# Conditioned trunk layer with HGRN, S5, convolution, gating and MLP

A Trainium2 kernel in Tile, and a series of changes to it. Each change is traced through the code, then its result is given.

The kernel walks five token blocks, one of 256 context tokens and four of 512 latent tokens. Pass 1 normalises and modulates each block, runs split hi/lo matmuls for the gates, and feeds `hgrn_local`, a generator that builds within-chunk scores level by level for head pairs. S5, convolution and gated-MLP paths write their shares of `mixD`, which `mix_out` reads back ahead of the MLP phases. The matrix engine writes PSUM tiles, the scalar and vector engines evacuate them, GpSimd shares elementwise work, and most loads and stores go out on the sync queue. Order comes from tracked accesses to tiles and from slot counts per tag in pools stacked on the left and right sides of SBUF.

## The inputs

The reference program's inputs, by name, type and shape:

~~~text
x_prompt: float32 [1, 256, 1024]
x_sample: float32 [1, 2048, 1024]
state_hgrn: float32 [1, 1, 2, 4, 64, 64]
state_s5_re: float32 [1, 1, 2, 16, 64]
state_s5_im: float32 [1, 1, 2, 16, 64]
c: float32 [1, 1024]
c_ctx: float32 [1024]
norm1_g: float32 [1, 1024]
norm2_g: float32 [1, 1024]
ada_w: float32 [1, 1024, 6144]
ada_b: float32 [1, 6144]
w_in: float32 [1, 1024, 2560]
conv_w: float32 [1, 31, 256]
conv_b: float32 [1, 256]
conv_ln_g: float32 [1, 256]
conv_ln_b: float32 [1, 256]
gmlp_norm_g: float32 [1, 256]
gmlp_ws: float32 [1, 4, 128, 128]
gmlp_bs: float32 [1, 4, 128]
hgrn_lb_logits: float32 [2, 1, 256]
hgrn_norm_g: float32 [1, 256]
s5_a_re: float32 [1, 2, 16, 64]
s5_a_im: float32 [1, 2, 16, 64]
s5_log_dt: float32 [1, 2, 16]
s5_b_re: float32 [1, 2, 16, 64, 16]
s5_b_im: float32 [1, 2, 16, 64, 16]
s5_c_re: float32 [1, 2, 16, 16, 64]
s5_c_im: float32 [1, 2, 16, 16, 64]
s5_d: float32 [1, 256]
s5_glu_w: float32 [1, 256, 256]
s5_glu_b: float32 [1, 256]
w_out: float32 [1, 1024, 1024]
mlp_w1: float32 [1, 1024, 4096]
mlp_w2: float32 [1, 4096, 1024]
final_norm_g: float32 [1024]
~~~

## The kernel

This version passes the check below. Parts that the changes do not touch are left out, as marked.

~~~python
import math
from contextlib import ExitStack
import numpy as np
import concourse.bass as bass
import concourse.tile as tile
from concourse import mybir
from concourse._compat import with_exitstack
F32 = mybir.dt.float32
F32R = mybir.dt.float32r
I32 = mybir.dt.int32
AF = mybir.ActivationFunctionType
ALU = mybir.AluOpType
AX = mybir.AxisListType
PSUM = bass.MemoryType.PSUM
DRAM = bass.MemoryType.DRAM
D_MODEL = 1024
GW = 256
GRID_W = 64
EPS = 1e-6
F_MIN = 1e-30
CONV_K = 31
PAD = 15
HEADS = 4
DK = 64
S5G = 16
S5L = 8
CTX = 256
LAT = 2048
TOK = CTX + LAT
JC = CTX // S5L
JL = LAT // S5L
J = JC + JL
CH = 128
NCH = TOK // CH
TWO_PI = 2.0 * math.pi
BLOCKS = [(0, 256, 0)] + [(256 + 512 * i, 512, 1) for i in range(4)]
DEFER = (1, 3)
AHEAD = 2
X0 = 3132
ROT = ((0, 1, 2, 3), (0, 1))
P1_ORDER = [1, 2, 3, 4, 0]
class Carve:
    def __init__(self, tile_):
        self.t, self.end, self.tags, self.n = tile_, 0, {}, {}
    def tile(self, shape, dt, tag, name, bufs=1):
        size = int(np.prod(shape[1:]))
        if tag not in self.tags:
            self.tags[tag] = (self.end, size)
            self.end += size * bufs
        at, most = self.tags[tag]
        i = self.n[tag] = (self.n.get(tag, -1) + 1) % bufs
        assert size <= most and self.end <= self.t.shape[1]
        v = self.t[:, at + i * most:at + i * most + size]
        if len(shape) > 2:
            v = v.rearrange("p (a b) -> p a b", a=shape[1])
        return v
@with_exitstack
def trunk_kernel(ctx, tc, I, O):
    nc = tc.nc
    V, A, G, PE, SP = nc.vector, nc.scalar, nc.gpsimd, nc.tensor, nc.sync
    dram = ctx.enter_context(tc.tile_pool(name="dram", bufs=1, space=DRAM))
    cst = ctx.enter_context(tc.tile_pool(name="cst", bufs=1))
    wts = ctx.enter_context(tc.tile_pool(name="wts", bufs=1))
    act = ctx.enter_context(tc.tile_pool(name="act", bufs=1))
    psums = {}
    uid = [0]
    def nm(s):
        uid[0] += 1
        return f"{s}_{uid[0]}"
    def pg():
        return psums["g"].tile([128, 512], F32, tag="pg", name=nm("pg"))
    def pa():
        return psums["a"].tile([128, 512], F32, tag="pa", name=nm("pa"))
    def pb():
        return psums["b"].tile([128, 512], F32, tag="pb", name=nm("pb"))
    def pdd():
        return psums["d"].tile([128, 512], F32, tag="pd", name=nm("pd"))
    def psc():
        return psums["s"].tile([128, 1024], F32, tag="ps", name=nm("psc"))
    def f32(ap):
        return ap.bitcast(F32)
    def const(name, shape, src, dt=F32, pool=None, q=None):
        t = (pool or cst).tile(shape, dt, tag=name, name=name)
        (q or SP).dma_start(t, src)
        return t
    s5p = cst.tile([128, 3, 16], F32, tag="s5p", name="s5p")
# ... lines 87 to 93 left out
    ones = cst.tile([128, 128], F32, tag="ones", name="ones")
    V.memset(ones, 1.0)
    hones = cst.tile([128, 128], F32, tag="hones", name="hones")
# ... lines 97 to 99 left out
    hind = cst.tile([128, 2], F32, tag="hind", name="hind")
    V.tensor_copy(hind, hones[:, 0:128:64])
    epsb = cst.tile([128, 1], F32, tag="epsb", name="epsb")
    V.memset(epsb, EPS)
    lb = cst.tile([128, 4], F32, tag="lb", name="lb")
    omlb = cst.tile([128, 4], F32, tag="omlb", name="omlb")
    lbt = cst.tile([128, 4], F32, tag="lbt", name="lbt")
# ... lines 107 to 114 left out
    def wtile():
        return wts.tile([128, 2, 1024], F32R, tag="whl", name=nm("whl"), bufs=4)
    def split_unit(raw, pool_only, w=1024, every=3, t=None):
        t = t or wtile()
        hi, lo = t[:, 0, :], t[:, 1, :]
        A.activation(hi[:, :w], raw[:, :w], AF.Copy)
        nlo[0] += 1
        if pool_only or nlo[0] % every == 0:
            for h_ in (slice(0, 512), slice(512, w)):
                G.tensor_tensor(lo[:, h_], raw[:, h_], f32(hi[:, h_]), ALU.subtract)
        else:
            V.tensor_tensor(lo[:, :w], raw[:, :w], f32(hi[:, :w]), ALU.subtract)
        return hi, lo
    def load_unit(src, pool_only=True, every=3):
        raw = wts.tile([128, 1024], F32, tag="wraw", name=nm("wraw"), bufs=3)
        SP.dma_start(raw, src)
        return split_unit(raw, pool_only, every=every)
    kept = {}
    def kept_unit(name, i, pool_only=True, every=3, keep=True):
        t = wtile()
        if (name, i) in kept:
            SP.dma_start(f32(t), f32(kept[name, i]))
            return t[:, 0, :], t[:, 1, :]
        raw = wts.tile([128, 1024], F32, tag="wraw", name=nm("wraw"), bufs=3)
        SP.dma_start(raw, I[name][i])
        split_unit(raw, pool_only, every=every, t=t)
        kept[name, i] = dt_(f"{name}_hl{i}", [128, 2, 1024], F32R)
        SP.dma_start(f32(kept[name, i]), f32(t))
        return t[:, 0, :], t[:, 1, :]
    def gemm_cm(ps, n, unit, hs, ts=None):
        ts = ts or slice(0, n)
        hi, lo = unit
        for k in range(8):
# ... lines 148 to 152 left out
    csil = cst.tile([128, 8, 2], F32, tag="csil", name="csil")
    A.activation(csil, cond, AF.Sigmoid)
    V.tensor_tensor(csil, csil, cond, ALU.mult)
    adaT = cst.tile([128, 48, 2], F32, tag="adaT", name="adaT")
    gs1 = cst.tile([128, 2, 8], F32, tag="gs1", name="gs1")
    gs2 = cst.tile([128, 2, 8], F32, tag="gs2", name="gs2")
    def dt_(name, shape, dt=F32):
        return dram.tile(shape, dt, tag=name, name=name)
    NB = len(BLOCKS)
# ... lines 162 to 172 left out
    def xblock(pool, b, bufs=1, w=None, halves=1, engs=None, pos=False):
        t0, n, _ = BLOCKS[b]
        x8 = pool.tile([128, 8, w or n], F32, tag="x8", name=nm("x8"), bufs=bufs)
        for h_ in range(halves):
            ks = slice(h_ * 8 // halves, (h_ + 1) * 8 // halves)
            SP.dma_start(x8[:, ks, :n], I["xT"][:, t0:t0 + n].rearrange("(k p) t -> p k t", p=128)[:, ks])
            if pos and h_ == 0:
                SP.dma_start(posr, I["pos_r"])
                SP.dma_start(posc, I["pos_c"])
        if b > 0:
            r0 = (t0 - CTX) // GRID_W
            nr = n // GRID_W
            for k in range(8):
                v = x8[:, k, :n].rearrange("p (r c) -> p r c", c=GRID_W)
                if k < 4:
                    p_ = posr[:, k, r0:r0 + nr].unsqueeze(2).to_broadcast([128, nr, GRID_W])
                else:
                    p_ = posc[:, k - 4, :].unsqueeze(1).to_broadcast([128, nr, GRID_W])
                (engs or (G, V))[k % len(engs or (G, V))].tensor_tensor(v, v, p_, ALU.add)
        return x8
    def rms_rstd(pool, x8, n, eng=None, ps=None, cols=False):
        acc = None
        for k in range(8):
            sq = pool.tile([128, x8.shape[2]], F32, tag="sq", name=nm("sq"), bufs=2)
            A.activation(sq[:, :n], x8[:, k, :n], AF.Square)
            if acc is None:
                acc = sq
            else:
                (eng or G).tensor_tensor(acc[:, :n], acc[:, :n], sq[:, :n], ALU.add)
        ps = ps or pa()
        if cols:
            return rstd_cols(acc, n, 1.0 / D_MODEL, ps)
        PE.matmul(ps[:, :n], ones, acc[:, :n], start=True, stop=True)
        return rstd_of(ps, n, 1.0 / D_MODEL)
    def rstd_sums(sq, n, ps, heads=1):
        ind = hind if heads > 1 else ones[:, 0:1]
        for i in range(n // 128):
            PE.matmul(ps[:, i * heads:(i + 1) * heads], sq[:, i * 128:(i + 1) * 128], ind, start=True, stop=True)
    def rstd_rows(n, scale, ps, heads=1, in_place=False, sums=None):
        m = n // 128
        r = act.tile([128, 8], F32, tag="rcol", name=nm("rcol"), bufs=2)[:, :m * heads]
# ... lines 214 to 222 left out
        rstd = act.tile([128, 512], F32, tag="rstd", name=nm("rstd"), bufs=2)
        A.activation(rstd[:, :n], ps[:, :n], AF.Copy)
        return rstd
    def rstd_cols(sq, n, scale, ps, heads=1, in_place=False):
        rstd_sums(sq, n, ps, heads=heads)
        return rstd_rows(n, scale, ps, heads, in_place)
    def rstd_of(ps, n, scale, in_place=False):
        A.activation(ps[:, :n], ps[:, :n], AF.Sqrt, bias=epsb, scale=scale)
        rstd = ps if in_place else act.tile([128, 512], F32, tag="rstd", name=nm("rstd"), bufs=2)
        V.reciprocal(rstd[:, :n], ps[:, :n])
        return rstd
    def hl(pool, w=512):
        hi = pool.tile([128, w], F32R, tag="hi", name=nm("hi"))
        lo = pool.tile([128, w], F32R, tag="lo", name=nm("lo"))
        return hi, lo
    def modulate1(pool, hpool, x8, n, rstd, gain, shift, k, w=512, t=None):
        if t is None:
            t = pool.tile([128, w], F32, tag="hm", name=nm("hm"), bufs=2)
# ... lines 241 to 245 left out
    def modulate(pool, hpool, x8, n, rstd, gain, shift, w=512, hms=None):
        return [modulate1(pool, hpool, x8, n, rstd, gain, shift, k, w, hms and hms[k % 2]) for k in range(8)]
    rt8 = cst.tile([128, 16], F32, tag="rt8", name="rt8")
    def s5_pack(pk):
        cut = lambda o, k: pk[:, 16 * o:16 * o + 16 * k]
        pw = {q: (cut(2 + i, 1), cut(3 + i, 1)) for i, q in ((0, 1), (2, 2), (4, 4))}
        pb = [cut(8 + 16 * i, 16).rearrange("p (g n) -> p g n", g=16) for i in range(2)]
        pc = [cut(40 + 16 * i, 16).rearrange("p (g n) -> p g n", g=16) for i in range(2)]
        return cut(0, 1), cut(1, 1), pw, pb, pc
    def cmul(eng, o, a, b, tmp):
        eng.tensor_tensor(o[0], a[0], b[0], ALU.mult)
        eng.tensor_tensor(tmp, a[1], b[1], ALU.mult)
        eng.tensor_tensor(o[0], o[0], tmp, ALU.subtract)
        eng.tensor_tensor(o[1], a[0], b[1], ALU.mult)
        eng.tensor_tensor(tmp, a[1], b[0], ALU.mult)
        eng.tensor_tensor(o[1], o[1], tmp, ALU.add)
    def s5_small(sp):
        def sm(tag, shape=(128, 16)):
            return sp.tile(list(shape), F32, tag=tag, name=nm(tag))
# ... lines 265 to 267 left out
        def tt(o, a, b, op):
            V.tensor_tensor(o, a, b, op)
# ... lines 270 to 288 left out
        MAGIC = 12582912.0
# ... lines 290 to 299 left out
        def sincos(si, co, cm1, r):
            A.activation(si, r, AF.Sin)
            A.activation(cm1, r, AF.Sin, scale=0.5)
            V.scalar_tensor_tensor(cm1, cm1, -2.0, cm1, ALU.mult, ALU.mult)
            V.tensor_scalar(co, cm1, 1.0, None, ALU.add)
# ... lines 305 to 330 left out
        def csq(o, a):
            tt(o[0], a[0], a[0], ALU.mult)
            tt(t1, a[1], a[1], ALU.mult)
            tt(o[0], o[0], t1, ALU.subtract)
            V.scalar_tensor_tensor(o[1], a[0], 2.0, a[1], ALU.mult, ALU.mult)
# ... lines 336 to 355 left out
    def s5_tables(sp, scr, small):
        def sm(tag, shape=(128, 16)):
            return sp.tile(list(shape), F32, tag=tag, name=nm(tag))
# ... lines 359 to 383 left out
        def cm(o, a, br, bi, g_, n):
            t = [sm(x, (128, 512))[:, :2 * g_ * n].rearrange("p (r g n) -> p r g n", r=2, n=n) for x in ("tA", "tB")]
            for t_, b_ in zip(t, (br, bi)):
                V.tensor_tensor(t_, a, b_.unsqueeze(1).unsqueeze(3).to_broadcast([128, 2, g_, n]), ALU.mult)
            V.tensor_tensor(o[:, 0], t[0][:, 0], t[1][:, 1], ALU.subtract)
            V.tensor_tensor(o[:, 1], t[0][:, 1], t[1][:, 0], ALU.add)
        for q in range(4):
# ... lines 391 to 403 left out
            for ri in range(2):
# ... lines 405 to 407 left out
                ps = psums["t" if q < 2 else "u"].tile([128, 512], F32, tag="pt", name=nm("pt"))
# ... lines 409 to 426 left out
            ps = psums["t" if q < 2 else "u"].tile([128, 512], F32, tag="pt", name=nm("pt"))
# ... lines 428 to 438 left out
    def s5_kernels():
        for s in range(8):
            SP.dma_start(tabD[:, 16 * s:16 * s + 16, 0:128].rearrange("g c f -> c g f"),
                         kdD[:, :, 7 - s:15 - s, :].rearrange("c g d o -> c g (d o)"))
    def ada_late(ap_):
        c32 = cond32(ap_)
        for q in range(16):
            aws = []
            for r in range(2):
                aw = ap_.tile([128, 4, 256], F32, tag="awt", name=nm("awt"), bufs=2)
                SP.dma_start(aw, I["ada_w1"][q, :, 4 * r:4 * r + 4, :])
                aws.append(aw)
            ada_unit(pb(), aws, c32, ap_, slice(16 + 2 * q, 18 + 2 * q))
            if q == 11:
                for c in range(2):
                    V.scalar_tensor_tensor(gs2[:, c, :], adaT[:, 32:40, c], 1.0, n2g, ALU.add, ALU.mult)
            yield
    tot = cst.tile([128, 4, NCH], F32, tag="tot", name="tot")
    def pass1_save(b, hs):
        n = BLOCKS[b][1]
        if b != P1_ORDER[-1]:
            for k in range(8):
                SP.dma_start(f32(hD[b][0, :, k, :]), f32(hs[k][0][:, :n]))
                SP.dma_start(f32(hD[b][1, :, k, :]), f32(hs[k][1][:, :n]))
    def pass1_h(b, xp, hp, pre):
        t0, n, c = BLOCKS[b]
        x8, rstd = pre
        hs = modulate(xp, hp, x8, n, rstd, gs1[:, c, :], adaT[:, 0:8, c])
        pass1_save(b, hs)
        return hs
    def pass1_x(b, xp):
        x8 = xblock(xp, b, w=512, halves=4)
        return x8, rms_rstd(xp, x8, BLOCKS[b][1], V)
    def gemm_tm(ps, w, xs, wh, wl, first, last):
        xh, xl = xs
        PE.matmul(ps[:, :w], xh, wh, start=first, stop=False)
        PE.matmul(ps[:, :w], xl, wh, start=False, stop=False)
        PE.matmul(ps[:, :w], xh, wl, start=False, stop=last)
    def t_out(b, i, ps, vt, p1):
        A.activation(vt[:, i, :], ps[:, 0:256], AF.Copy)
        st = p1.tile([128, 256], F32, tag="st", name=nm("st"), bufs=2)
# ... lines 480 to 483 left out
    def vt_tile(p1):
        return p1.tile([128, 4, 256], F32, tag="vt", name=nm("vt"), bufs=2)
    def q_out(b, ps, p1):
        n = BLOCKS[b][1]
        qn = p1.tile([128, 512], F32, tag="qn", name=nm("qn"))
        A.activation(qn[:, :n], ps[:, :n], AF.Sigmoid)
        V.tensor_tensor(qn[:, :n], ps[:, :n], qn[:, :n], ALU.mult)
        return qn
    def f_tile(p1):
        return p1.tile([128, 1024], F32, tag="f", name=nm("f"), bufs=2)
    def f_out(b, h, ps, f):
        n = BLOCKS[b][1]
        v = f[:, (h % 2) * n:(h % 2 + 1) * n]
        A.activation(v, ps[:, :n], AF.Sigmoid)
        A.activation(v, v, AF.Identity, bias=lb[:, h:h + 1], scale=omlb[:, h:h + 1])
    def pass1_t(b, hs, p1):
        us = [kept_unit("w_p1t", i) for i in range(4)]
        vt = vt_tile(p1)
        for i in range(BLOCKS[b][1] // CH):
            ps = pg()
            for k in range(8):
                wh, wl = (x[:, (k % 2) * 512:(k % 2) * 512 + 512] for x in us[k // 2])
                gemm_tm(ps, 512, [x[:, i * 128:(i + 1) * 128] for x in hs[k]], wh, wl, k == 0, k == 7)
            t_out(b, i, ps, vt, p1)
        return vt
    def pass1_g(b, pair, hs, p1):
        n = BLOCKS[b][1]
        ps = pg()
        gemm_cm(ps, n, kept_unit("w_p1c", 3 * pair), hs)
        qn = q_out(b, ps, p1)
        f = f_tile(p1)
        for hh in range(2):
            ps = pg()
            gemm_cm(ps, n, kept_unit("w_p1c", 3 * pair + 1 + hh), hs)
            f_out(b, 2 * pair + hh, ps, f)
        return qn, f
    def cond32(rpool):
        c32 = rpool.tile([128, 8, 32], F32, tag="c32", name=nm("c32"))
        G.memset(c32, 0.0)
        G.tensor_copy(c32[:, :, 0:2], csil)
        return c32
    def ada_unit(pt, aws, c32, rpool, blocks):
        for r in range(2):
            for j in range(4):
                PE.matmul(pt[32 * j:32 * j + 32, 0:256], c32[:, 4 * r + j, :], aws[r][:, j, :],
                          start=r == 0, stop=r == 1)
        row = rpool.tile([128, 256], F32, tag="row", name=nm("row"))
        A.activation(row, pt[:, 0:256], AF.Copy)
        for j in range(2):
            PE.matmul(pt[:, 256 + 2 * j:258 + 2 * j], row[:, j * 128:(j + 1) * 128], sel, start=True, stop=True)
        V.tensor_tensor(adaT[:, blocks, :], pt[:, 256:260].rearrange("p (j c) -> p j c", j=2),
                        adab[:, blocks].unsqueeze(2).to_broadcast([128, 2, 2]), ALU.add)
    def first_block(b, adap, xp, hp, p1):
        t0, n, c = BLOCKS[b]
        m = n // CH
        w = 512 + 2 * 128
        def load(k):
            aw = adap.tile([128, 8, 256], F32, tag="aw", name=nm("aw"), bufs=2)
            SP.dma_start(aw, I["ada_w0"][k])
            raw = wts.tile([128, 1024], F32, tag="wraw", name=nm("wraw"), bufs=3)
            SP.dma_start(raw[:, 0:512], I["w_p1t"][k // 2][:, (k % 2) * 512:(k % 2) * 512 + 512])
            SP.dma_start(raw[:, 512:w].rearrange("p (u f) -> p u f", u=2),
                         I["w_p1c"][0:2, :, k * 128:(k + 1) * 128].rearrange("u p f -> p u f"))
            return aw, raw
        c32 = cond32(adap)
        x8 = xblock(xp, b, w=512, halves=4, engs=(V, G, V), pos=True)
        loads = [load(k) for k in range(4)]
        yield
        ps = pg()
        for k in range(0, 8, 2):
            sq = [xp.tile([128, 512], F32, tag=tag, name=nm("sq"), bufs=2) for tag in ("sq", "hm")]
            for i in range(2):
                A.activation(sq[i][:, :n], x8[:, k + i, :n], AF.Square)
            V.tensor_tensor(sq[0][:, :n], sq[0][:, :n], sq[1][:, :n], ALU.add)
            PE.matmul(ps[:, :n], ones, sq[0][:, :n], start=k == 0, stop=k == 6)
        rstd = rstd_of(ps, n, 1.0 / D_MODEL)
        yield
        pts, pcs = None, None
        hs, ws_ = [], []
        def ready(k):
            aw, raw = loads[k]
            ada_unit(pa(), (aw[:, 0:4], aw[:, 4:8]), c32, adap, slice(k, k + 9, 8))
            V.scalar_tensor_tensor(gs1[:, :, k], adaT[:, 8 + k, :], 1.0, n1g[:, k:k + 1].to_broadcast([128, 2]),
                                   ALU.add, ALU.mult)
            hs.append(modulate1(xp, hp, x8, n, rstd, gs1[:, c, :], adaT[:, 0:8, c], k))
            ws_.append(split_unit(raw, True, w))
        ready(0)
        for k in range(8):
            if k < 7:
                ready(k + 1)
            hi, lo = ws_[k]
            if k == 0:
                pts = [psums["w"].tile([128, 512], F32, tag="pw", name=nm("pw")) for _ in range(m - 1)] + [pg()]
                pcs = [pg(), pg()]
            for i in range(m):
                gemm_tm(pts[i], 512, [x[:, i * 128:(i + 1) * 128] for x in hs[k]], hi[:, 0:512], lo[:, 0:512],
                        k == 0, k == 7)
            for i in range(2):
                ws = slice(512 + 128 * i, 640 + 128 * i)
                PE.matmul(pcs[i][:, :n], hi[:, ws], hs[k][0][:, :n], start=k == 0, stop=False)
                PE.matmul(pcs[i][:, :n], hi[:, ws], hs[k][1][:, :n], start=False, stop=False)
                PE.matmul(pcs[i][:, :n], lo[:, ws], hs[k][0][:, :n], start=False, stop=k == 7)
            if k + 4 < 8:
                loads.append(load(k + 4))
        state0.append((b, pts, pcs, hs, p1))
    state0 = []
    def first_out():
# ... lines 591 to 599 left out
        ps = pg()
        gemm_cm(ps, n, kept_unit("w_p1c", 2), hs)
        f_out(b, 1, ps, f)
        first.extend((hs, vt, (qn, f)))
    first = []
    def hgrn_local(b, pair, qn, f, vt, p1, qz, Sx, masks_):
        t0, n, c = BLOCKS[b]
        n2 = 2 * n
        m = n // CH
        m2 = 2 * m
        c0 = t0 // CH
        def w(tag):
            return p1.tile([128, 1024], F32, tag=tag, name=nm(tag), bufs=2)
        kt, q, at = w("kt"), w("q"), w("at")
        f = f[:, :n2]
        for hh in range(2):
            for d in range(2):
                SP.dma_start(q[64 * d:64 * d + 64, hh * n:(hh + 1) * n], qn[hh * 64:hh * 64 + 64, :n])
        G.tensor_scalar(kt[:, :n2], f, -1.0, 1.0, ALU.mult, ALU.add)
        V.tensor_scalar(f, f, F_MIN, None, ALU.max)
        sc = psc()
        for i in range(m2):
            s_ = slice(i * 128, i * 128 + 128)
            PE.matmul(sc[:, s_], kt[:, s_], q[:, s_], start=True, stop=True)
        V.tensor_tensor(q[:, :n2], q[:, :n2], f, ALU.mult)
        A.activation(at[:, :n2], sc[:, :n2], AF.Copy)
        yield
        tcur = f
        tnx = p1.tile([128, 768], F32, tag="tnx", name=nm("tnx"), bufs=2)
        a3 = at[:, :n2].rearrange("p (m t) -> p m t", t=128)
        for lv in range(7):
            cs = 1 << lv
            mm = n2 // (2 * cs)
            def v4(t, lo_, hi_, half):
                return t[lo_:hi_, :n2].rearrange("p (m two c) -> p m two c", two=2, c=cs)[:, :, half, :]
            tv = tcur.rearrange("p (m two) -> p m two", two=2)
            def tb(lo_, hi_, half):
                return tv[lo_:hi_, :, half:half + 1].to_broadcast([64, mm, cs])
            if lv < len(qz):
                z = qz[lv]
            else:
                z = p1.tile([128, 1024], F32, tag="qzr", name=nm("qzr"), bufs=2)
# ... lines 642 to 644 left out
            A.activation(v4(z, 64, 128, 0), v4(q, 64, 128, 0), AF.Copy)
            sc = psc()
            hm = mm // 2
            for hh in range(2):
                for i in range(hh * m, hh * m + m):
                    s_ = slice(i * 128, i * 128 + 128)
                    PE.matmul(sc[:, s_], kt[:, s_], z[:, s_], start=True, stop=True)
                hs_ = slice(hh * hm, hh * hm + hm)
                for eng, lo_, hi_, half in ((V, 0, 64, 0), (G, 64, 128, 1)):
                    kv = v4(kt, lo_, hi_, half)[:, hs_, :]
                    eng.tensor_tensor(kv, kv, tb(lo_, hi_, 1 - half)[:, hs_, :], ALU.mult)
            V.tensor_tensor(v4(q, 0, 64, 1), v4(q, 0, 64, 1), tb(0, 64, 0), ALU.mult)
            V.tensor_tensor(v4(q, 64, 128, 0), v4(q, 64, 128, 0), tb(64, 128, 1), ALU.mult)
            if lv == 6:
                V.tensor_tensor(tot[:, 2 * pair:2 * pair + 2, c0:c0 + m],
                                tv[:, :, 0].rearrange("p (h m) -> p h m", h=2),
                                tv[:, :, 1].rearrange("p (h m) -> p h m", h=2), ALU.mult)
            else:
                nxt = tnx[:, 512 * (lv % 2):512 * (lv % 2) + mm]
                V.tensor_tensor(nxt, tv[:, :, 0], tv[:, :, 1], ALU.mult)
                tcur = nxt
            s3 = sc[:, :n2].rearrange("p (m t) -> p m t", t=128)
            if lv >= 5:
                for o_ in range(0, 128, cs):
                    x_ = o_ ^ cs
                    A.activation(a3[o_:o_ + cs, :, x_:x_ + cs], s3[o_:o_ + cs, :, x_:x_ + cs], AF.Copy)
            else:
                V.copy_predicated(a3, masks_[:, lv, :].unsqueeze(1).to_broadcast([128, m2, 128]), s3)
            yield
        SP.dma_start(qD[b][:, 2 * pair:2 * pair + 2, :], q[:, :n2].rearrange("p (h t) -> p h t", h=2))
        pt = psc()
        for i in range(m2):
            PE.transpose(pt[:, i * 128:i * 128 + 128], kt[:, i * 128:i * 128 + 128], ident)
        A.activation(kt[:, :n2], pt[:, :n2], AF.Copy)
        po = psc()
        for i in range(m):
            for hh in range(2):
                h = 2 * pair + hh
                PE.matmul(po[hh * 64:hh * 64 + 64, i * 128:i * 128 + 128], vt[:, i, h * 64:h * 64 + 64],
                          at[:, hh * n + i * 128:hh * n + i * 128 + 128], start=True, stop=True)
        ol = at
        A.activation(ol[:, :n], po[:, :n], AF.Copy)
        SP.dma_start(oD[b][:, pair, :], ol[:, :n])
        for hh in range(2):
            h = 2 * pair + hh
            for i in range(m):
                o_ = 512 + (hh * m + i) * 64
                PE.matmul(po[:, o_:o_ + 64], kt[:, hh * n + i * 128:hh * n + i * 128 + 128],
                          vt[:, i, h * 64:h * 64 + 64], start=True, stop=True)
# ... lines 694 to 719 left out
    def s5_io(sp):
        s0 = sp.tile([128, 2, 16], F32, tag="s0", name="s0")
        SP.dma_start(s0[:, 0, :], I["state_s5_re"])
        SP.dma_start(s0[:, 1, :], I["state_s5_im"])
        return s0
    def s5_ctx(sp, phc, rtc):
        def w(tag):
            return sp.tile([128, 16, JC], F32, tag=tag, name=nm(tag))
        u = w("u")
        pu = pdd()
        for q in range(4):
            zc = sp.tile([JC, 8, 64], F32, tag="zc", name=nm("zc"), bufs=2)
            SP.dma_start(zc, s5uD[0][:, 64 * q:64 * q + 64].rearrange("(j s) c -> j s c", s=8))
            uc = sp.tile([JC, 4, 128], F32, tag="uc", name=nm("uc"))
# ... lines 734 to 740 left out
        for q in range(4):
            ta = sp.tile([128, 4, 256], F32, tag="ta", name=nm("ta"), bufs=2)
# ... lines 743 to 753 left out
        yield
        def rot(eng, a):
            m = [w(f"m{i}") for i in range(4)]
            for o, x, y_ in ((m[0], a[0], phc[0]), (m[1], a[1], phc[1]), (m[2], a[1], phc[0]), (m[3], a[0], phc[1])):
                eng.tensor_tensor(o, x, y_, ALU.mult)
            return m
# ... lines 760 to 769 left out
        so = sp.tile([128, 2, 16], F32, tag="so", name="so")
# ... lines 771 to 782 left out
        for q in range(4):
            tb = sp.tile([128, 4, 384], F32, tag="tb", name=nm("tb"), bufs=2)
# ... lines 785 to 790 left out
        for qh in range(2):
            yc = sp.tile([128, 4, 256], F32, tag="ta", name=nm("yc"), bufs=2)
# ... lines 793 to 800 left out
    def s5_lat(sp, s0):
        pk = sp.tile([128, 72 * 16], F32, tag="pk", name="pk2")
        SP.dma_start(pk, smD)
        _, _, _, pb, pc = s5_pack(pk)
        for q in range(4):
            cs = slice(64 * q, 64 * q + 64)
            zl = sp.tile([128, 2, 8, 64], F32, tag="zl", name=nm("zl"))
            for a in range(2):
                SP.dma_start(zl[:, a], s5uD[1][1024 * a:1024 * a + 1024, cs].rearrange("(j s) c -> j s c", s=8))
            ul = sp.tile([128, 2, 4, 128], F32, tag="ul", name=nm("ul"))
# ... lines 811 to 813 left out
            yl = sp.tile([128, 2, 8, 64], F32, tag="yl", name=nm("yl"))
            for gq in range(4):
                g = 4 * q + gq
                def w(tag, bufs=2):
                    return sp.tile([128, JL], F32, tag=tag, name=nm(tag), bufs=bufs)
                tab = sp.tile([128, 640], F32, tag="tab", name=nm("tab"), bufs=2)
                SP.dma_start(tab, tabD[g])
                ph = sp.tile([128, 2, JL], F32, tag="ph", name=nm("ph"), bufs=2)
                v = [ph[:, ri, :].rearrange("p (a b) -> p a b", a=16) for ri in range(2)]
                cmul(G, v, [x[:, g, :].unsqueeze(1).to_broadcast([128, 16, 16]) for x in pb],
                     [x[:, g, :].unsqueeze(2).to_broadcast([128, 16, 16]) for x in pc],
                     sp.tile([128, 16, 16], F32, tag="tC", name=nm("tC")))
# ... lines 826 to 834 left out
                d2 = sp.tile([128, 2, JL], F32, tag="d", name=nm("d"), bufs=2)
# ... lines 836 to 839 left out
                def rot(a, dve):
                    m = [w(f"m{i}", 1 if i < 3 else 2) for i in range(4)]
                    for i, (x, y_) in enumerate(((0, pr), (1, pi), (1, pr), (0, pi))):
                        (V if i in dve else G).tensor_tensor(m[i], a[:, x, :], y_, ALU.mult)
                    return m
                m = rot(d2, ROT[0])
                V.tensor_tensor(m[0], m[0], m[1], ALU.add)
                V.tensor_tensor(m[2], m[2], m[3], ALU.subtract)
                gg = sp.tile([128, 2, JL], F32, tag="d", name=nm("gg"), bufs=2)
                for ri in range(2):
                    V.tensor_tensor_scan(gg[:, ri, :], rt8[:, g:g + 1].to_broadcast([128, JL]), m[2 * ri],
                                         s0[:, ri, g:g + 1], ALU.mult, ALU.add)
                m = rot(gg, ROT[1])
                hh = sp.tile([128, 2, JL], F32, tag="hh", name=nm("hh"), bufs=2)
                e = JL - 1
                V.tensor_copy(hh[0:64, :, 0], s0[0:64, :, g])
                V.tensor_copy(hh[64:128, :, e], s0[64:128, :, g])
                for ri, (x, y_, op) in enumerate(((m[0], m[1], ALU.subtract), (m[2], m[3], ALU.add))):
                    V.tensor_tensor(hh[0:64, ri, 1:JL], x[0:64, 0:e], y_[0:64, 0:e], op)
                    V.tensor_tensor(hh[64:128, ri, 0:e][:, ::-1], x[64:128, 0:e], y_[64:128, 0:e], op)
                ps = pdd()
                for a in range(2):
                    as_ = slice(128 * a, 128 * a + 128)
                    PE.matmul(ps[:, as_], u[:, as_], tab[:, 0:128], start=True, stop=False)
                    PE.matmul(ps[:, as_], hh[:, 0, as_], tab[:, 384:512], start=False, stop=False)
                    PE.matmul(ps[:, as_], hh[:, 1, as_], tab[:, 512:640], start=False, stop=True)
                A.activation(yl[:, :, :, 16 * gq:16 * gq + 16],
                             ps[:, :JL].rearrange("j (a s c) -> j a s c", a=2, s=8), AF.Copy)
                yield
            for a in range(2):
                SP.dma_start(s5yD[1][1024 * a:1024 * a + 1024, cs].rearrange("(j s) c -> j s c", s=8), yl[:, a])
    def s5_out(b, sp):
        t0, n, _ = BLOCKS[b]
        yt = sp.tile([128, n // 128, 256], F32, tag="ytk", name=nm("ytk"))
        src = s5yD[0] if b == 0 else s5yD[1][t0 - CTX:t0 - CTX + n]
        SP.dma_start(yt[:, :n // 128, :], src.rearrange("(i p) c -> p i c", p=128))
        yc = []
        for hf in range(2):
            ps = pb()
            for i in range(n // 128):
                PE.transpose(ps[:, i * 128:(i + 1) * 128], yt[:, i, hf * 128:(hf + 1) * 128], ident)
            y = sp.tile([128, n], F32, tag=f"yo{hf}", name=nm("yo"))
            A.activation(y[:, :n], ps[:, :n], AF.Copy)
            t = sp.tile([128, n], F32, tag="gt", name=nm("gt"))
            A.activation(t[:, :n], ps[:, :n], AF.Square)
            c_ = 2.0 * math.sqrt(2.0 / math.pi)
            V.tensor_scalar(t[:, :n], t[:, :n], c_ * 0.044715, c_, ALU.mult, ALU.add)
            V.tensor_tensor(t[:, :n], t[:, :n], y[:, :n], ALU.mult)
            A.activation(t[:, :n], t[:, :n], AF.Sigmoid)
            V.tensor_tensor(y[:, :n], y[:, :n], t[:, :n], ALU.mult)
            yc.append(y)
        for hf in range(2):
            ps = pb()
            for k in range(2):
                PE.matmul(ps[:, :n], gluw[:, k, hf * 128:hf * 128 + 128], yc[k][:, :n], start=k == 0, stop=k == 1)
            sg = sp.tile([128, n], F32, tag="gt", name=nm("sgd"))
            A.activation(sg[:, :n], ps[:, :n], AF.Sigmoid, bias=glub[:, hf:hf + 1])
            V.tensor_tensor(sg[:, :n], sg[:, :n], yc[hf][:, :n], ALU.mult)
            SP.dma_start(mixD[b][:, 6 + hf, :], sg[:, :n])
    def pass2(b, p2, hp, hs, Sx, gates, gmg, gmw, gmb):
# ... lines 900 to 902 left out
        if hs is None:
            hs = []
            for k in range(8):
                hi, lo = hl(hp)
                SP.dma_start(f32(hi[:, :n]), f32(hD[b][0, :, k, :]))
                SP.dma_start(f32(lo[:, :n]), f32(hD[b][1, :, k, :]))
                hs.append((hi, lo))
        def w(tag, bufs=1):
            return p2.tile([128, 512], F32, tag=tag, name=nm(tag), bufs=bufs)
# ... lines 912 to 921 left out
            yield
        us = [kept_unit("w_p2t", i, False, 2) for i in range(2)]
        vraw = p2.tile([128, 4, 256], F32, tag="vraw", name=nm("vraw"), bufs=1)
        sr = p2.tile([128, 16], F32, tag="sr", name=nm("sr"))
        ssq, rs = sr[:, 0:4], sr[:, 4:8]
        for i in range(m):
            ps = pg()
# ... lines 929 to 937 left out
        yield
        A.activation(rs[:, :m], ssq[:, :m], AF.Sqrt, bias=epsb, scale=1.0 / GW)
        V.reciprocal(rs[:, :m], rs[:, :m])
        for i in range(m):
# ... lines 942 to 968 left out
    def hgrn_out(b, pair, p2, sg, Sx):
# ... lines 970 to 972 left out
        def w(tag, bufs=1):
            return p2.tile([128, 512], F32, tag=tag, name=nm(tag), bufs=bufs)
# ... lines 975 to 993 left out
    def conv(b, p2):
        t0, n, c = BLOCKS[b]
        u2 = p2.tile([128, 2, n + 2 * PAD], F32, tag="u2", name=nm("u2"), bufs=1)
# ... lines 997 to 1005 left out
        def w(tag, bufs=1):
            return p2.tile([128, n], F32, tag=tag, name=nm(tag), bufs=bufs)
# ... lines 1008 to 1033 left out
    def tmp(p3, n):
        return p3.tile([128, n], F32, tag="t", name=nm("t"), bufs=4)
    def mix_out(b, p3, hp, tick, sqp=None, w=None):
        t0, n, c = BLOCKS[b]
        x8 = xblock(p3, b, p3_bufs[n])
        hs = []
        for k in range(8):
            mx = tmp(p3, n)
            SP.dma_start(mx, mixD[b][:, k, :])
            hi, lo = hl(hp, w or n)
            A.activation(hi[:, :n], mx, AF.Copy)
            V.tensor_tensor(lo[:, :n], mx, f32(hi[:, :n]), ALU.subtract)
            hs.append((hi, lo))
        for o in range(8):
            ps = pg()
            gemm_cm(ps, n, load_unit(I["w_out"][o], False, 3 if b == 0 else 3), hs)
            V.scalar_tensor_tensor(x8[:, o, :n], ps[:, :n], adaT[:, 16 + o, c:c + 1], x8[:, o, :n],
                                   ALU.mult, ALU.add)
            tick()
        return x8, rms_rstd(sqp or p3, x8, n, V if sqp else G, cols=b == 0)
    def mlp_in(b, x8, rstd, p3, hp, hms=None):
        n, c = BLOCKS[b][1:]
        return modulate(p3, hp, x8, n, rstd, gs2[:, c, :], adaT[:, 24:32, c], n, hms)
    def mlp_up(b, quart, h2, p3, hp, tick):
        n = BLOCKS[b][1]
        fs = []
        for f in range(8):
            ps = pg()
            gemm_cm(ps, n, load_unit(I["mlp_w1"][8 * quart + f], False, 3 if b == 0 else 3), h2)
            r = tmp(p3, n)
            A.activation(r, ps[:, :n], AF.Relu)
            V.tensor_tensor(r, r, r, ALU.mult)
            hi, lo = hl(hp, n)
            A.activation(hi, r, AF.Copy)
            V.tensor_tensor(lo, r, f32(hi), ALU.subtract)
            fs.append((hi, lo))
            tick()
        return fs
# ... lines 1072 to 1093 left out
    posr = cst.tile([128, 4, 32], F32, tag="posr", name="posr")
    posc = cst.tile([128, 4, 64], F32, tag="posc", name="posc")
    n2g = cst.tile([128, 8], F32, tag="n2g", name="n2g")
    fng = cst.tile([128, 8], F32, tag="fng", name="fng")
    cvw = cst.tile([128, 2, 31], F32, tag="cvw", name="cvw")
    cvb = cst.tile([128, 2], F32, tag="cvb", name="cvb")
    lng = cst.tile([128, 2], F32, tag="lng", name="lng")
    lnb = cst.tile([128, 2], F32, tag="lnb", name="lnb")
    hgg = cst.tile([128, 2], F32, tag="hgg", name="hgg")
    glub = cst.tile([128, 2], F32, tag="glub", name="glub")
# ... lines 1104 to 1113 left out
    def pool(stack, name, bufs=1, side="left"):
        return stack.enter_context(tc.tile_pool(name=name, bufs=bufs, side=side))
    def psum(stack, **banks):
        for key, n in banks.items():
            psums[key] = stack.enter_context(tc.tile_pool(name=nm("ps" + key), bufs=n, space=PSUM))
    def run(gen):
        for _ in gen:
            pass
    def step(gen, k=1):
        for _ in range(k):
            next(gen, None)
    psum(ctx, g=3, a=1)
    edge = pool(ctx, "edge", side="right").tile([128, 8], F32, tag="edge", name="edge")
    G.memset(edge, 0.0)
    e2 = ExitStack()
    spool = pool(e2, "spool", side="right")
    scr = spool.tile([128, 2, 2304], F32, tag="Sl", name="scr")
    hp = None
    with ExitStack() as e1:
        p1a = pool(e1, "p1a")
        es = ExitStack()
        s5s = pool(es, "s5s")
        s5t = pool(es, "s5t")
        psum(es, t=1)
        with ExitStack() as ea:
            psum(ea, w=3)
            adap = pool(ea, "adap")
            hp = pool(e2, "hp", 8, side="right")
            ex = ExitStack()
            xp = pool(ex, "xp", side="right")
            start = first_block(P1_ORDER[0], adap, xp, hp, p1a)
            step(start, 1)
            small = s5_small(s5s)
# ... lines 1147 to 1155 left out
        psum(e1, s=2)
        Sx = [spool.tile([128, 4, 4, 64], F32, tag="Sc", name="Sc"),
              spool.tile([128, 4, LAT // CH + 2, 64], F32, tag="Sl", name="Sl")]
        pre = pass1_x(P1_ORDER[1], xp)
        state = [hs, vt, pre]
        def prep(i):
            b, pair = P1_ORDER[i // 2], i % 2
            if i == 0:
                g_ = gates
            else:
                if pair == 0:
                    state[1] = pass1_t(b, state[0], p1a)
                g_ = pass1_g(b, pair, state[0], p1a)
            vt = state[1]
            if pair == 1 and i // 2 + 1 < NB:
                state[0] = pass1_h(P1_ORDER[i // 2 + 1], xp, hp, state[2])
                if i // 2 + 2 < NB:
                    state[2] = pass1_x(P1_ORDER[i // 2 + 2], xp)
                else:
                    ex.close()
            return g_ + (vt,)
        ready = [prep(0), prep(1)]
        p1 = pool(e1, "p1")
        masks_ = const("masks", [128, 5, 128], I["masks"], I32, p1, SP)
        qz = [p1.tile([128, 1024], F32, tag=f"qz{lv}", name=f"qz{lv}") for lv in range(3)]
        for z in qz:
            G.memset(z, 0.0)
        prev = None
        for i in range(2 * NB):
            cur = hgrn_local(P1_ORDER[i // 2], i % 2, *ready[i], p1, qz, Sx, masks_)
            for _ in range(5):
                step(cur)
# ... lines 1188 to 1192 left out
            if i + 2 < 2 * NB:
                ready.append(prep(i + 2))
        run(prev)
        hs = state[0]
        p2 = pool(e2, "p2", side="right")
        gm = [const("gmg", [128, 256], I["gmlp_norm_g"], F32, p2, SP),
              const("gmw", [128, 4, 128], I["gmlp_ws"], F32, p2, SP),
              const("gmb", [128, 2, 128], I["gmlp_bs"], F32, p2, SP)]
# ... lines 1201 to 1213 left out
    def x0():
        return Carve(x0p.tile([128, X0], F32, tag="x0", name=nm("x0")))
    gluw = lcst.tile([128, 2, 256], F32, tag="gluw", name="gluw")
# ... lines 1217 to 1220 left out
    phc = sk.tile([128, 2, 16, JC], F32, tag="phc", name="phc")
    SP.dma_start(phc.rearrange("p r g j -> p (r g j)"), phcD)
    phc = [phc[:, 0], phc[:, 1]]
    rtc = sk.tile([128, 16, JC], F32, tag="rtc", name="rtc")
# ... lines 1225 to 1251 left out
    def tick():
        nt[0] += 1
        if nt[0] % 3 == 0:
            step(s5)
            step(late)
    def none():
        pass
    class Sq:
        def tile(self, shape, dt, tag, name, bufs):
            return p2.tile([128, 512], F32, tag="uv", name=name, bufs=2)
    x8, rstd = mix_out(0, x0(), hp, tick, Sq(), 512)
    e2.close()
    e4 = ExitStack()
    h30 = pool(e4, "h30", 19, side="right")
    p30 = pool(e4, "p30", side="right")
    cv1 = pool(e4, "cv1", side="right")
    hms = cv1.tile([128, 2, 512 + 2 * PAD], F32, tag="u2", name="hms")
    h2 = mlp_in(0, x8, rstd, p30, h30, [hms[:, i, 0:256] for i in range(2)])
# ... lines 1270 to 1274 left out
    e3.close()
    e5 = ExitStack()
    psum(e5, b=4)
    p3 = pool(e5, "p3")
    with ExitStack() as e:
        s5_out(1, pool(e, "so1"))
    pad = pool(e5, "pad").tile([128, 16], F32, tag="pad", name="pad")
    G.memset(pad, 0.0)
    h3a = pool(e5, "h3a", 9)
    fs = mlp_up(0, 3, h2, p30, h30, none)
    nxt = mix_out(1, p3, h3a, none)
# ... lines 1286 to 1288 left out
    e4.close()
    h3b = pool(e5, "h3b", 11, side="right")
    so = pool(e5, "so", side="right")
    for b in range(1, NB):
        x8, h2 = nxt
# ... lines 1294 to 1313 left out
def _layout(x):
    f = np.float32
    c = {}
    A = lambda n: np.asarray(x[n])
# ... lines 1318 to 1320 left out
    def chan(v, k):
        return v.reshape(k, 128).T
# ... lines 1323 to 1330 left out
    def unit(cols):
        return cols.reshape(8, 128, 128).transpose(1, 0, 2).reshape(128, 1024)
# ... lines 1333 to 1363 left out
    c["sel"] = np.tile(np.eye(32, 2, dtype=f), (4, 1))
# ... lines 1365 to 1370 left out
    def table(n):
        a = np.arange(n, dtype=f)[:, None] * freq
        v = np.concatenate([np.sin(a), np.cos(a)], 1).T
        return v.reshape(4, 128, n).transpose(1, 0, 2)
# ... lines 1375 to 1377 left out
_OUTS = {"yT": (1024, TOK), "hgrn": (128, 4, 64), "s5_re": (128, 16), "s5_im": (128, 16)}
def kernel(**inputs):
# ... lines 1380 to 1384 left out
    for name, a in laid.items():
        arrays[f"in_{name}_dram"] = a
        I[name] = nc.dram_tensor(f"in_{name}_dram", a.shape, mybir.dt.from_np(a.dtype), kind="ExternalInput").ap()
    for name, shape in _OUTS.items():
        O[name] = nc.dram_tensor(f"out_{name}_dram", shape, F32, kind="ExternalOutput").ap()
# ... lines 1390 to 1399 left out
~~~

## The check

Each version is built for the chip and then run in the instruction-level simulator with its race detector on. The run must end, and the outputs must be finite and agree with the reference within bounds. A version can fail by a data race (a PSUM bank conflict among them), a semaphore race, a deadlock, NaN or inf, wrong values, a read of memory that it has not written, or a refusal by the build. The simulator fills memory that was never written with NaN and refuses most reads of bytes that still belong to an earlier tile. Tile gives a tile its slot at its first write; tiles of one tag take their slots in the order in which the code first writes them, while other ready work may be reordered; a deadlock over slots is found when the kernel is built.

## Change 1, to the kernel above

~~~diff
--- before.py
+++ after.py
@@ -448,7 +448,7 @@
                 aw = ap_.tile([128, 4, 256], F32, tag="awt", name=nm("awt"), bufs=2)
                 SP.dma_start(aw, I["ada_w1"][q, :, 4 * r:4 * r + 4, :])
                 aws.append(aw)
-            ada_unit(pb(), aws, c32, ap_, slice(16 + 2 * q, 18 + 2 * q))
+            ada_unit(pb(), aws, c32, ap_, slice(16 + 2 * q, 18 + 2 * q), A)
             if q == 11:
                 for c in range(2):
                     V.scalar_tensor_tensor(gs2[:, c, :], adaT[:, 32:40, c], 1.0, n2g, ALU.add, ALU.mult)
@@ -522,7 +522,7 @@
         G.memset(c32, 0.0)
         G.tensor_copy(c32[:, :, 0:2], csil)
         return c32
-    def ada_unit(pt, aws, c32, rpool, blocks):
+    def ada_unit(pt, aws, c32, rpool, blocks, eng=None):
         for r in range(2):
             for j in range(4):
                 PE.matmul(pt[32 * j:32 * j + 32, 0:256], c32[:, 4 * r + j, :], aws[r][:, j, :],
@@ -531,6 +531,10 @@
         A.activation(row, pt[:, 0:256], AF.Copy)
         for j in range(2):
             PE.matmul(pt[:, 256 + 2 * j:258 + 2 * j], row[:, j * 128:(j + 1) * 128], sel, start=True, stop=True)
+        if eng is A:
+            for j, o in enumerate(range(blocks.start, blocks.stop)):
+                A.activation(adaT[:, o, :], pt[:, 256 + 2 * j:258 + 2 * j], AF.Identity, bias=adab[:, o:o + 1])
+            return
         V.tensor_tensor(adaT[:, blocks, :], pt[:, 256:260].rearrange("p (j c) -> p j c", j=2),
                         adab[:, blocks].unsqueeze(2).to_broadcast([128, 2, 2]), ALU.add)
     def first_block(b, adap, xp, hp, p1):
@@ -617,12 +621,18 @@
                 SP.dma_start(q[64 * d:64 * d + 64, hh * n:(hh + 1) * n], qn[hh * 64:hh * 64 + 64, :n])
         G.tensor_scalar(kt[:, :n2], f, -1.0, 1.0, ALU.mult, ALU.add)
         V.tensor_scalar(f, f, F_MIN, None, ALU.max)
+        al = p1.tile([128, 256], F32, tag="al", name=nm("al"), bufs=2)
+        def score(sc, i, z, c, x):
+            for j in range(128 // c):
+                s_, t_ = (slice(i * 128 + c * r, i * 128 + c * r + c) for r in (j, j ^ x))
+                PE.matmul(sc[c * j:c * j + c, c * i:c * i + c], kt[:, s_], z[:, t_], start=True, stop=True)
+        def blocks(sc, c):
+            return sc[:, :c * m2].rearrange("p (m t) -> p m t", t=c)
         sc = psc()
         for i in range(m2):
-            s_ = slice(i * 128, i * 128 + 128)
-            PE.matmul(sc[:, s_], kt[:, s_], q[:, s_], start=True, stop=True)
+            score(sc, i, q, 32, 0)
         V.tensor_tensor(q[:, :n2], q[:, :n2], f, ALU.mult)
-        A.activation(at[:, :n2], sc[:, :n2], AF.Copy)
+        A.activation(al[:, :32 * m2], sc[:, :32 * m2], AF.Copy)
         yield
         tcur = f
         tnx = p1.tile([128, 768], F32, tag="tnx", name=nm("tnx"), bufs=2)
@@ -663,13 +673,16 @@
                 nxt = tnx[:, 512 * (lv % 2):512 * (lv % 2) + mm]
                 V.tensor_tensor(nxt, tv[:, :, 0], tv[:, :, 1], ALU.mult)
                 tcur = nxt
-            s3 = sc[:, :n2].rearrange("p (m t) -> p m t", t=128)
             if lv >= 5:
                 for o_ in range(0, 128, cs):
                     x_ = o_ ^ cs
-                    A.activation(a3[o_:o_ + cs, :, x_:x_ + cs], s3[o_:o_ + cs, :, x_:x_ + cs], AF.Copy)
+                    A.activation(a3[o_:o_ + cs, :, x_:x_ + cs], blocks(sc, cs)[o_:o_ + cs], AF.Copy)
             else:
-                V.copy_predicated(a3, masks_[:, lv, :].unsqueeze(1).to_broadcast([128, m2, 128]), s3)
+                V.copy_predicated(blocks(al, 32), masks_[:, lv, :].unsqueeze(1).to_broadcast([128, m2, 32]),
+                                  blocks(sc, 32))
+            if lv == 4:
+                for o_ in range(0, 128, 32):
+                    A.activation(a3[o_:o_ + 32, :, o_:o_ + 32], blocks(al, 32)[o_:o_ + 32], AF.Copy)
             yield
         SP.dma_start(qD[b][:, 2 * pair:2 * pair + 2, :], q[:, :n2].rearrange("p (h t) -> p h t", h=2))
         pt = psc()
@@ -850,13 +863,14 @@
                     V.tensor_tensor_scan(gg[:, ri, :], rt8[:, g:g + 1].to_broadcast([128, JL]), m[2 * ri],
                                          s0[:, ri, g:g + 1], ALU.mult, ALU.add)
                 m = rot(gg, ROT[1])
+                sq = sp.tile([128, 2, JL], F32, tag="d", name=nm("sq"), bufs=2)
                 hh = sp.tile([128, 2, JL], F32, tag="hh", name=nm("hh"), bufs=2)
                 e = JL - 1
-                V.tensor_copy(hh[0:64, :, 0], s0[0:64, :, g])
-                V.tensor_copy(hh[64:128, :, e], s0[64:128, :, g])
+                A.activation(sq[:, :, 0], s0[:, :, g], AF.Copy)
                 for ri, (x, y_, op) in enumerate(((m[0], m[1], ALU.subtract), (m[2], m[3], ALU.add))):
-                    V.tensor_tensor(hh[0:64, ri, 1:JL], x[0:64, 0:e], y_[0:64, 0:e], op)
-                    V.tensor_tensor(hh[64:128, ri, 0:e][:, ::-1], x[64:128, 0:e], y_[64:128, 0:e], op)
+                    V.tensor_tensor(sq[:, ri, 1:JL], x[:, 0:e], y_[:, 0:e], op)
+                A.activation(hh[0:64], sq[0:64], AF.Copy)
+                A.activation(hh[64:128], sq[64:128, :, ::-1], AF.Copy)
                 ps = pdd()
                 for a in range(2):
                     as_ = slice(128 * a, 128 * a + 128)
@@ -1176,7 +1190,9 @@
             return g_ + (vt,)
         ready = [prep(0), prep(1)]
         p1 = pool(e1, "p1")
-        masks_ = const("masks", [128, 5, 128], I["masks"], I32, p1, SP)
+        masks_ = p1.tile([128, 5, 32], I32, tag="masks", name="masks")
+        for o_ in range(0, 128, 32):
+            SP.dma_start(masks_[o_:o_ + 32], I["masks"][o_:o_ + 32, :, o_:o_ + 32])
         qz = [p1.tile([128, 1024], F32, tag=f"qz{lv}", name=f"qz{lv}") for lv in range(3)]
         for z in qz:
             G.memset(z, 0.0)
@@ -1278,7 +1294,7 @@
     p3 = pool(e5, "p3")
     with ExitStack() as e:
         s5_out(1, pool(e, "so1"))
-    pad = pool(e5, "pad").tile([128, 16], F32, tag="pad", name="pad")
+    pad = pool(e5, "pad").tile([128, 112], F32, tag="pad", name="pad")
     G.memset(pad, 0.0)
     h3a = pool(e5, "h3a", 9)
     fs = mlp_up(0, 3, h2, p30, h30, none)
~~~

The change stores hgrn_local scores as compact blocks with a smaller masks_, moves adaT writes in ada_late to the scalar engine, stages hh through sq, and widens pad. Two things are to be checked: whether the matmuls of every level write sc in the layout that blocks(sc, c) reads, and whether sq can take a "d" slot without displacing a tile still to be read.

In the level loop the write is still `PE.matmul(sc[:, s_], kt[:, s_], z[:, s_], start=True, stop=True)` with `s_ = slice(i * 128, i * 128 + 128)`, so chunk i fills columns 128i to 128i+127. The readers now take `blocks(sc, 32)`, columns 32i to 32i+31 for chunk i, and at level 6 `blocks(sc, 64)`. For a 512-token block m2 is 8, and the 32-wide read spans columns 0–255, which hold chunks 0 and 1 only. Chunk 5 reads columns 160–191, which are queries 32–63 of chunk 1. Only the first diagonal pass goes through `score`, so the layouts disagree at all seven levels.

Tag "d" is first written in the order d2, gg, sq over two slots. sq takes d2's slot, and its first write waits until the products of `rot(d2, ROT[0])` have read d2. No tile still to be read is displaced.

Every column read was written, so the scores are finite, but from chunk 1 on they belong to other chunks. `at` carries them through the `po` matmuls into `oD`, and the token outputs are wrong.

Verdict: it gives wrong values.

Result: the version gave wrong values.

~~~text
output 0 (1, 256, 1024): relative error 1.046e-01 (under 2e-2 is asked for); farthest at (0, 255, 863): -8.509299278259277 for 3.0554957389831543
output 1 (1, 2048, 1024): relative error 6.150e-02 (under 2e-2 is asked for); farthest at (0, 223, 957): -26.663402557373047 for -16.8778018951416
output 2 (1, 1, 2, 4, 64, 64): relative error 2.432e-06 (under 2e-2 is asked for); farthest at (0, 0, 0, 0, 37, 40): 1.5346715450286865 for 1.5346839427947998
output 3 (1, 1, 2, 16, 64): relative error 1.127e-05 (under 2e-2 is asked for); farthest at (0, 0, 1, 0, 38): -0.010078052058815956 for -0.010081807151436806
output 4 (1, 1, 2, 16, 64): relative error 1.136e-05 (under 2e-2 is asked for); farthest at (0, 0, 1, 0, 60): 0.007663701195269823 for 0.007658813148736954
~~~

## Change 2, to the kernel above

~~~diff
--- before.py
+++ after.py
@@ -617,12 +617,18 @@
                 SP.dma_start(q[64 * d:64 * d + 64, hh * n:(hh + 1) * n], qn[hh * 64:hh * 64 + 64, :n])
         G.tensor_scalar(kt[:, :n2], f, -1.0, 1.0, ALU.mult, ALU.add)
         V.tensor_scalar(f, f, F_MIN, None, ALU.max)
+        al = p1.tile([128, 256], F32, tag="al", name=nm("al"), bufs=2)
+        def score(sc, i, z, c, x):
+            for j in range(128 // c):
+                s_, t_ = (slice(i * 128 + c * r, i * 128 + c * r + c) for r in (j, j ^ x))
+                PE.matmul(sc[c * j:c * j + c, c * i:c * i + c], kt[:, s_], z[:, t_], start=True, stop=True)
+        def blocks(sc, c):
+            return sc[:, :c * m2].rearrange("p (m t) -> p m t", t=c)
         sc = psc()
         for i in range(m2):
-            s_ = slice(i * 128, i * 128 + 128)
-            PE.matmul(sc[:, s_], kt[:, s_], q[:, s_], start=True, stop=True)
+            score(sc, i, q, 32, 0)
         V.tensor_tensor(q[:, :n2], q[:, :n2], f, ALU.mult)
-        A.activation(at[:, :n2], sc[:, :n2], AF.Copy)
+        A.activation(al[:, :32 * m2], sc[:, :32 * m2], AF.Copy)
         yield
         tcur = f
         tnx = p1.tile([128, 768], F32, tag="tnx", name=nm("tnx"), bufs=2)
@@ -647,8 +653,7 @@
             hm = mm // 2
             for hh in range(2):
                 for i in range(hh * m, hh * m + m):
-                    s_ = slice(i * 128, i * 128 + 128)
-                    PE.matmul(sc[:, s_], kt[:, s_], z[:, s_], start=True, stop=True)
+                    score(sc, i, z, max(32, cs), lv >= 5)
                 hs_ = slice(hh * hm, hh * hm + hm)
                 for eng, lo_, hi_, half in ((V, 0, 64, 0), (G, 64, 128, 1)):
                     kv = v4(kt, lo_, hi_, half)[:, hs_, :]
@@ -663,13 +668,16 @@
                 nxt = tnx[:, 512 * (lv % 2):512 * (lv % 2) + mm]
                 V.tensor_tensor(nxt, tv[:, :, 0], tv[:, :, 1], ALU.mult)
                 tcur = nxt
-            s3 = sc[:, :n2].rearrange("p (m t) -> p m t", t=128)
             if lv >= 5:
                 for o_ in range(0, 128, cs):
                     x_ = o_ ^ cs
-                    A.activation(a3[o_:o_ + cs, :, x_:x_ + cs], s3[o_:o_ + cs, :, x_:x_ + cs], AF.Copy)
+                    A.activation(a3[o_:o_ + cs, :, x_:x_ + cs], blocks(sc, cs)[o_:o_ + cs], AF.Copy)
             else:
-                V.copy_predicated(a3, masks_[:, lv, :].unsqueeze(1).to_broadcast([128, m2, 128]), s3)
+                V.copy_predicated(blocks(al, 32), masks_[:, lv, :].unsqueeze(1).to_broadcast([128, m2, 32]),
+                                  blocks(sc, 32))
+            if lv == 4:
+                for o_ in range(0, 128, 32):
+                    A.activation(a3[o_:o_ + 32, :, o_:o_ + 32], blocks(al, 32)[o_:o_ + 32], AF.Copy)
             yield
         SP.dma_start(qD[b][:, 2 * pair:2 * pair + 2, :], q[:, :n2].rearrange("p (h t) -> p h t", h=2))
         pt = psc()
@@ -1176,7 +1184,9 @@
             return g_ + (vt,)
         ready = [prep(0), prep(1)]
         p1 = pool(e1, "p1")
-        masks_ = const("masks", [128, 5, 128], I["masks"], I32, p1, SP)
+        masks_ = p1.tile([128, 5, 32], I32, tag="masks", name="masks")
+        for o_ in range(0, 128, 32):
+            SP.dma_start(masks_[o_:o_ + 32], I["masks"][o_:o_ + 32, :, o_:o_ + 32])
         qz = [p1.tile([128, 1024], F32, tag=f"qz{lv}", name=f"qz{lv}") for lv in range(3)]
         for z in qz:
             G.memset(z, 0.0)
@@ -1278,7 +1288,7 @@
     p3 = pool(e5, "p3")
     with ExitStack() as e:
         s5_out(1, pool(e, "so1"))
-    pad = pool(e5, "pad").tile([128, 16], F32, tag="pad", name="pad")
+    pad = pool(e5, "pad").tile([128, 112], F32, tag="pad", name="pad")
     G.memset(pad, 0.0)
     h3a = pool(e5, "h3a", 9)
     fs = mlp_up(0, 3, h2, p30, h30, none)
~~~

The change has hgrn_local compute only the score blocks it keeps, collects levels below 5 in al, shrinks masks_ to 32 columns, and widens pad. Two things are to be checked: whether score fills every element of sc that blocks reads, with the intended key and query positions, and whether the copies at levels 4, 5 and 6 together write all of at before the po matmuls.

In `score`, matmul j puts the keys of block j on partitions cj to cj+c-1 and the queries of block `j ^ x` in columns ci to ci+c-1. At c = 32 four matmuls fill 128 partitions; at level 6 `max(32, cs)` is 64 and two do. i covers 0 to m2-1, so the c*m2 columns of `blocks(sc, c)`, at most 512, are all written. They fit one 2 KiB bank, and the Trainium skill's PSUM page says a group's first matmul clears written-bits, not data. `lv >= 5` pairs j with j ^ 1, which is `x_ = o_ ^ cs`. Both slices stay inside chunk i, so the `kv` products made for hh = 0 leave hh = 1's operands alone.

`A.activation(al[:, :32 * m2], sc[:, :32 * m2], AF.Copy)` writes every al column in use before levels 0–4 overwrite masked positions. For each 32-row group, level 4 copies its own 32 columns of `a3`, level 5 the neighbouring 32, level 6 the other 64: 128 in all. Levels 5 and 6 overwrote those off-diagonal columns in the kernel above too, so the dropped mask columns never decided anything. The `po` matmuls follow the loop and wait for these copies.

Verdict: it passes the check.

Result: the version passed the check.

## Change 3, on top of change 2

~~~diff
--- before.py
+++ after.py
@@ -448,7 +448,7 @@
                 aw = ap_.tile([128, 4, 256], F32, tag="awt", name=nm("awt"), bufs=2)
                 SP.dma_start(aw, I["ada_w1"][q, :, 4 * r:4 * r + 4, :])
                 aws.append(aw)
-            ada_unit(pb(), aws, c32, ap_, slice(16 + 2 * q, 18 + 2 * q))
+            ada_unit(pb(), aws, c32, ap_, slice(16 + 2 * q, 18 + 2 * q), A)
             if q == 11:
                 for c in range(2):
                     V.scalar_tensor_tensor(gs2[:, c, :], adaT[:, 32:40, c], 1.0, n2g, ALU.add, ALU.mult)
@@ -522,7 +522,7 @@
         G.memset(c32, 0.0)
         G.tensor_copy(c32[:, :, 0:2], csil)
         return c32
-    def ada_unit(pt, aws, c32, rpool, blocks):
+    def ada_unit(pt, aws, c32, rpool, blocks, eng=None):
         for r in range(2):
             for j in range(4):
                 PE.matmul(pt[32 * j:32 * j + 32, 0:256], c32[:, 4 * r + j, :], aws[r][:, j, :],
@@ -531,6 +531,10 @@
         A.activation(row, pt[:, 0:256], AF.Copy)
         for j in range(2):
             PE.matmul(pt[:, 256 + 2 * j:258 + 2 * j], row[:, j * 128:(j + 1) * 128], sel, start=True, stop=True)
+        if eng is A:
+            for j, o in enumerate(range(blocks.start, blocks.stop)):
+                A.activation(adaT[:, o, :], pt[:, 256 + 2 * j:258 + 2 * j], AF.Identity, bias=adab[:, o:o + 1])
+            return
         V.tensor_tensor(adaT[:, blocks, :], pt[:, 256:260].rearrange("p (j c) -> p j c", j=2),
                         adab[:, blocks].unsqueeze(2).to_broadcast([128, 2, 2]), ALU.add)
     def first_block(b, adap, xp, hp, p1):
@@ -858,13 +862,14 @@
                     V.tensor_tensor_scan(gg[:, ri, :], rt8[:, g:g + 1].to_broadcast([128, JL]), m[2 * ri],
                                          s0[:, ri, g:g + 1], ALU.mult, ALU.add)
                 m = rot(gg, ROT[1])
+                sq = sp.tile([128, 2, JL], F32, tag="d", name=nm("sq"), bufs=2)
                 hh = sp.tile([128, 2, JL], F32, tag="hh", name=nm("hh"), bufs=2)
                 e = JL - 1
-                V.tensor_copy(hh[0:64, :, 0], s0[0:64, :, g])
-                V.tensor_copy(hh[64:128, :, e], s0[64:128, :, g])
+                A.activation(sq[:, :, 0], s0[:, :, g], AF.Copy)
                 for ri, (x, y_, op) in enumerate(((m[0], m[1], ALU.subtract), (m[2], m[3], ALU.add))):
-                    V.tensor_tensor(hh[0:64, ri, 1:JL], x[0:64, 0:e], y_[0:64, 0:e], op)
-                    V.tensor_tensor(hh[64:128, ri, 0:e][:, ::-1], x[64:128, 0:e], y_[64:128, 0:e], op)
+                    V.tensor_tensor(sq[:, ri, 1:JL], x[:, 0:e], y_[:, 0:e], op)
+                A.activation(hh[0:64], sq[0:64], AF.Copy)
+                A.activation(hh[64:128], sq[64:128, :, ::-1], AF.Copy)
                 ps = pdd()
                 for a in range(2):
                     as_ = slice(128 * a, 128 * a + 128)
@@ -930,7 +935,7 @@
             yield
         us = [kept_unit("w_p2t", i, False, 2) for i in range(2)]
         vraw = p2.tile([128, 4, 256], F32, tag="vraw", name=nm("vraw"), bufs=1)
-        sr = p2.tile([128, 16], F32, tag="sr", name=nm("sr"))
+        sr = p2.tile([128, 8], F32, tag="sr", name=nm("sr"))
         ssq, rs = sr[:, 0:4], sr[:, 4:8]
         for i in range(m):
             ps = pg()
~~~

The change moves the adaT writes in ada_late to the scalar engine, builds hh in s5_lat from a staging tile sq, and halves sr. Two things are to be checked: whether sq, in tag "d" with two slots, gives hh the same forward and reversed contents, and whether tiles laid over the shifted p2 bytes wait for the last accesses to the tiles there before.

sq gets `s0[:, :, g]` in column 0 and the 255 results of `x[:, 0:e]` and `y_[:, 0:e]` in columns 1–255, on all 128 partitions. Rows 0–63 are copied straight. On rows 64–127 `sq[64:128, :, ::-1]` sends column c to 255-c, so the state lands at e and result i at 254-i, where `[:, ::-1]` over 0:e put it. The slots go d2, gg, sq: sq waits for d2's readers in `rot(d2, ROT[0])`, the next d2 for gg's in `rot(gg, ROT[1])`, the next gg for the two copies into hh. Each wait points to earlier code, and no contents are lost.

sr drops from 64 to 32 bytes, and its views `sr[:, 0:4]` and `sr[:, 4:8]` fill what remains. p2 closes at `e2.close()`, and h30, p30 and cv1 open after it. A tile is released after all its accessors, and a first write waits for the tiles under its bytes, wherever the shift puts them.

In `ada_late`, `AF.Identity` with `bias=adab[:, o:o + 1]` performs the same addition for the two blocks of each call.

Verdict: it passes the check.

Result: the version passed the check.

## Change 4, on top of change 3

~~~diff
--- before.py
+++ after.py
@@ -466,8 +466,8 @@
         hs = modulate(xp, hp, x8, n, rstd, gs1[:, c, :], adaT[:, 0:8, c])
         pass1_save(b, hs)
         return hs
-    def pass1_x(b, xp):
-        x8 = xblock(xp, b, w=512, halves=4)
+    def pass1_x(b, xp, xq):
+        x8 = xblock(xq, b, w=512, halves=4)
         return x8, rms_rstd(xp, x8, BLOCKS[b][1], V)
     def gemm_tm(ps, w, xs, wh, wl, first, last):
         xh, xl = xs
@@ -935,7 +935,7 @@
             yield
         us = [kept_unit("w_p2t", i, False, 2) for i in range(2)]
         vraw = p2.tile([128, 4, 256], F32, tag="vraw", name=nm("vraw"), bufs=1)
-        sr = p2.tile([128, 8], F32, tag="sr", name=nm("sr"))
+        sr = p2.tile([128, 16], F32, tag="sr", name=nm("sr"))
         ssq, rs = sr[:, 0:4], sr[:, 4:8]
         for i in range(m):
             ps = pg()
@@ -1169,30 +1169,33 @@
         psum(e1, s=2)
         Sx = [spool.tile([128, 4, 4, 64], F32, tag="Sc", name="Sc"),
               spool.tile([128, 4, LAT // CH + 2, 64], F32, tag="Sl", name="Sl")]
-        pre = pass1_x(P1_ORDER[1], xp)
+        xqs = [pool(ex, "xq", side="right"), xp]
+        pre = pass1_x(P1_ORDER[1], xp, xqs[0])
         state = [hs, vt, pre]
+        early = []
         def prep(i):
             b, pair = P1_ORDER[i // 2], i % 2
             if i == 0:
                 g_ = gates
             else:
                 if pair == 0:
-                    state[1] = pass1_t(b, state[0], p1a)
+                    state[1] = early.pop() if early else pass1_t(b, state[0], p1a)
                 g_ = pass1_g(b, pair, state[0], p1a)
             vt = state[1]
             if pair == 1 and i // 2 + 1 < NB:
                 state[0] = pass1_h(P1_ORDER[i // 2 + 1], xp, hp, state[2])
                 if i // 2 + 2 < NB:
-                    state[2] = pass1_x(P1_ORDER[i // 2 + 2], xp)
+                    state[2] = pass1_x(P1_ORDER[i // 2 + 2], xp, xqs[(i // 2 + 1) % 2])
                 else:
                     ex.close()
             return g_ + (vt,)
         ready = [prep(0), prep(1)]
+        early.append(pass1_t(P1_ORDER[1], state[0], p1a))
         p1 = pool(e1, "p1")
         masks_ = p1.tile([128, 5, 32], I32, tag="masks", name="masks")
         for o_ in range(0, 128, 32):
             SP.dma_start(masks_[o_:o_ + 32], I["masks"][o_:o_ + 32, :, o_:o_ + 32])
-        qz = [p1.tile([128, 1024], F32, tag=f"qz{lv}", name=f"qz{lv}") for lv in range(3)]
+        qz = [wts.tile([128, 1024], F32, tag="wraw", name=f"qz{lv}", bufs=3) for lv in range(3)]
         for z in qz:
             G.memset(z, 0.0)
         prev = None
~~~

The change places the qz tiles in wts under tag "wraw", alternates x8 between xq and xp, runs one pass1_t early, and restores sr to 16 columns. Two things are to be checked: whether every kept_unit call during the hgrn_local loop can obtain any "wraw" slot it needs while qz is live, and whether the early vt has a slot while the previous vt is still read.

Tag "wraw" has `bufs=3`, and qz0, qz1 and qz2 take all three slots. `z = qz[lv]` is read at levels 0–2 of every `hgrn_local`, and the loop makes 2 * NB = 10 of them, so no slot returns before the tenth. A `kept_unit` call needs a "wraw" slot unless its unit is in `kept`. The early `pass1_t` enters w_p1t 0–3, `first_out` enters w_p1c 2, and `prep(1)` enters 3, 4 and 5. `first_block` splits w_p1c 0 and 1 straight from raw through `split_unit`, which enters nothing.

In the first loop trip `prep(2)` runs `pass1_g` with pair 0 and asks for w_p1c 0. Its raw tile waits for a qz slot. The qz tiles wait for the `hgrn_local` calls with i = 2 to 9. The call with i = 2 takes qn and f from `ready[2]`, and qn waits for the matmuls on the unit split from that raw tile. The circle is closed with three slots held and none to come.

The early vt is no part of it: "vt" has two slots, for the first block's vt and the early one. The build deadlocks.

Verdict: it deadlocks.

Result: the version deadlocked.

~~~text
DeadlockException: Deadlock detected!
Tile x8_462_3739 (needed by I-3740, InstDMACopy from kernel.py::178) is waiting for a slot of tag 'x8' of pool 'xp' (bufs=1); all of that tag's slots are held by x8_260_1495.
Tile wraw_301_1930 (needed by I-1931, InstDMACopy from kernel.py::139) is waiting for a slot of tag 'wraw' of pool 'wts' (bufs=3); all of that tag's slots are held by qz0_1693, qz1_1694, qz2_1695.
Tile hi_337_2503 (needed by I-2505, InstActivation from kernel.py::243) is waiting for a slot of tag 'hi' of pool 'hp' (bufs=8); all of that tag's slots are held by hi_237_1433, hi_240_1439, hi_243_1445, hi_246_1451, hi_249_1457, hi_252_1463, hi_255_1469, hi_258_1475.
[cut]
~~~
